# A change to a kernel

A Trainium2 kernel in raw Bass. Each change is traced through the code before it is run; then its result is given, and at the end why.

## The inputs

From the reference program:

~~~python
D_MODEL = 1024
BATCH = 1
SEQ = 512
DEPTH = 1
CHUNK = 64
N_LEFT_CHUNKS = 8
BAND = (N_LEFT_CHUNKS + 1) * CHUNK
A_HEADS = 8
A_HEAD_DIM = 64
A_WIDTH = A_HEADS * A_HEAD_DIM
REL_CLIP = 256
B_HEADS = 8
B_HEAD_DIM = 64
B_WIDTH = B_HEADS * B_HEAD_DIM
IDX_HEADS = 8
IDX_DIM = 32
TOPK_MAX = 256
Q_BLOCK = 128
ROPE_THETA = 500000.0
ROT_DIM_B = B_HEAD_DIM // 4
ROT_DIM_IDX = IDX_DIM // 4
EPS = 1e-6
NEG = -1e30
SPLIT_SIZES = (
    A_WIDTH, A_WIDTH, A_WIDTH, A_WIDTH,
    B_WIDTH, B_HEAD_DIM, B_HEAD_DIM, B_WIDTH,
    IDX_HEADS * IDX_DIM, IDX_DIM, IDX_HEADS,
    D_MODEL, D_MODEL,
)
IN_WIDTH = sum(SPLIT_SIZES)
DEPTH_2 = 2
N_MIXERS = 2
N_A_LAYERS = (DEPTH_2 + 1) // 2
N_B_LAYERS = DEPTH_2 // 2
HG_HEADS = 6
HG_KDIM = 128
HG_VDIM = 128
HG_CHUNK = 64
HG_F = HG_HEADS * HG_KDIM
HG_V = HG_HEADS * HG_VDIM
MLA_HEADS = 6
MLA_Q_LORA = 384
MLA_KV_LORA = 256
MLA_NOPE = 128
MLA_ROPE = 64
MLA_QK = MLA_NOPE + MLA_ROPE
MLA_VDIM = 128
ROPE_THETA_2 = 10000.0
MIX_W = 768
def setup_inputs(seed=0):
    out = dict(first_inputs(seed))
    for name, value in second_inputs(seed + 1).items():
        if name != "x":
            out[name + "_2"] = value
    return out
def setup_inputs(seed=0):
    import zlib
    import numpy as np
    out = dict(_drawn_inputs(seed))
    spreads = {}
    factors = {'norm_gain': 3.452,
     'b_merge': 8.0,
     'rel_bias': 5.569,
     'mix_norm_g_2': 3.402,
     'ffn_norm_g_2': 2.84,
     'mem_norm_g_2': 8.0,
     'mem_q_norm_g_2': 8.0,
     'mem_k_norm_g_2': 8.0,
     'conv_b_2': 2.913,
     'hg_lb_logits_2': 2.902,
     'hg_out_norm_g_2': 4.622,
     'mla_qa_norm_g_2': 8.0,
     'mla_kva_norm_g_2': 8.0,
     'mla_q_norm_g_2': 8.0,
     'mla_k_norm_g_2': 8.0}
    for name, (base, spread) in spreads.items():
        noise = np.random.default_rng([zlib.crc32(name.encode()), seed]).standard_normal(out[name].shape)
        drawn = base * np.exp(spread * noise) if base else spread * noise
        out[name] = __import__('jax').numpy.asarray(drawn.astype(out[name].dtype))
    for name, factor in factors.items():
        out[name] = (out[name] * factor).astype(out[name].dtype)
    return out
~~~

## The kernel

This version passes the check below. Parts that the changes do not touch are left out, as marked.

~~~python
import itertools
from contextlib import ExitStack
import numpy as np
import concourse.bass as bass
from concourse import mybir
F32 = mybir.dt.float32
F32R = mybir.dt.float32r
I32 = mybir.dt.int32
I8 = mybir.dt.int8
ALU = mybir.AluOpType
ACT = mybir.ActivationFunctionType
P = 128
TOK = 512
NT = TOK // P
D = 1024
KD = D // P
# ... lines 17 to 26 left out
MEM = 256
HG = 6
LEVELS = [64, 32, 16, 8, 4, 2, 1]
MLH = 6
# ... lines 31 to 44 left out
class Job:
    def __init__(self, slabs, banks, kts, empties):
        self.slabs, self.banks, self.kts, self.empties = slabs, banks, kts, empties
        self.done = slabs[-1] + 1
    def bank(self, t=0):
        return PLACE[self.banks[t]]
def plan_stream():
    jobs, emptied, place, before, n, u, at_ = {}, [], [], [], 0, 0, 0
    count = {"act": 0, "dve": 0}
    latest = {}
    def add(name, nslab, nbank, kts, who, among=(0, 1, 2, 3)):
        nonlocal n, u, at_
        jobs[name] = Job(list(range(n, n + nslab)), list(range(u, u + nbank)), kts, who)
        n += nslab
        for _ in range(nbank):
            count[who] += 1
            emptied.append((who, count[who]))
            b = among[at_ % len(among)]
            at_ = at_ % len(among) + 1
            place.append(b)
            before.append(latest.get(b))
            latest[b] = u
            u += 1
# ... lines 68 to 77 left out
    at_ = 0
    for k in range(KD):
        add(f"za{k}", 1, 1, KD, "act", (2, 4))
    at_ = 0
# ... lines 82 to 96 left out
    at_ = 0
    for k in range(2):
        add(f"hv{k}", 4, NT, KD, "act", (2, 3, 0, 1))
    for k in range(HG):
        add(f"hg{k}", 1, 1, KD, "dve", (GATE_BANK[k],))
# ... lines 102 to 108 stand in the diff
        for k in range(KD):
            add(f"dn{l}{k}", 3, 1, FF, "dve")
    ffn(0)
    assert at_ % 4 == 0
    for k in range(2):
        add(f"ckv{k}", 1, 1, KD, "dve")
# ... lines 115 to 118 left out
    add("ukn1", 1, 2, 2, "act")
    for k in range(2):
        add(f"qm1{k}", 1, 1, KD, "act")
    add("uqr0", 1, 2, 3, "act")
# ... lines 123 to 130 stand in the diff
JOBS, EMPTIED, PLACE, BEFORE, NSLAB = plan_stream()
NSLAB = -(-(NSLAB + SPLIT) // RING) * RING
SQB = {0: 0, 1: KD}
ACC = {0: 0, 1: KD - 1, **{q: 2 * (KD - 1) + q - 2 for q in range(2, 7)}}
XLB = {0: 0, 1: KD}
LATE = {2: 0, 4: KD, 5: 2 * KD, 6: 3 * KD}
def plan_heads():
    plan, idx, groups = {}, 0, {}
    for group, names, parts, m, nt in (("mk", [f"mk{l}{k}" for l in range(2) for k in range(2)], 1, 2, MEM // P),
# ... lines 140 to 151 left out
HEADS, GROUPS = plan_heads()
def spread_of(name):
    return HEADS[name][0] - 2 * (name[:2] in ("ho", "kn"))
def rooted(q):
    return q - (q > 5)
XTB = XLB
SPREAD_AT = [(4, 4), (5, 4), (5, 6)]
GATE_AT = {0: [1, 2, 4, 5, 7, 7], 5: [0, 1, 1, 2, 2, 3, 4, 5]}
# ... lines 160 to 165 stand in the diff
TURN = (_t1, _t2, float(2 * np.pi - _t1 - _t2))
HALFTURN = 3.1415925
ROUND = 12582912.0
def build(nc, stream, xt_in, memt_in, pars, convp, consts, rope_tabs, toep, masks8, resets, cz_in, pos_in, out):
    with ExitStack() as ctx:
        BASE = 16512
        KB = 1024
        def at(name, shape, kb, dt=F32):
            return nc.alloc_sbuf_tensor_at(name, shape, dt, offset=BASE + int(kb * KB))
        def bank(name):
            return ctx.enter_context(nc.psum_tensor(name, [P, TOK], F32))
        def sem(name):
            return ctx.enter_context(nc.semaphore(name))
# ... lines 179 to 196 left out
        ST = at("ST", [P, 32], 114)
        NR = at("NR", [P, NT, 1], 114.25)
        HR = at("HR", [P, 2, 24, 1], 114.375)
# ... lines 200 to 206 left out
        GA = at("GA", [P, 4, TOK], A0 + 32)
        GB = at("GB", [P, 4, TOK], A0 + 40)
# ... lines 209 to 220 left out
        YAH = at("YAH", [P, 4, TOK], A0 + 0, F32R)
        YAL = at("YAL", [P, 4, TOK], A0 + 8, F32R)
        YBL = at("YBL", [P, 4, TOK], A0 + 16, F32R)
        YBH = at("YBH", [P, 4, TOK], A0 + 24, F32R)
# ... lines 225 to 231 left out
        MKT = [at(f"MKT{l}", [P, 2, MEM], A0 + 84 + 4 * l) for l in range(2)]
        MVT = [at(f"MVT{l}", [P, 2, MEM], A0 + 86 + 4 * l) for l in range(2)]
        YH = at("YH", [P, KD, TOK], A0 + 0, F32R)
        YL = at("YL", [P, KD, TOK], A0 + 16, F32R)
        HB = at("HB", [P, HG, TOK], A0 + 0)
# ... lines 237 to 250 left out
        YH1 = at("YH1", [P, KD, TOK], A0 + 0, F32R)
        YL1 = at("YL1", [P, KD, TOK], A0 + 16, F32R)
        QN = at("QN", [P, MLH, TOK], A0 + 0)
        KN = at("KN", [P, MLH, TOK], A0 + 16)
        QR = at("QR", [P, 3, TOK], A0 + 32)
        KR = at("KR", [P, 3, TOK], A0 + 38)
        MV = at("MV", [P, NT, MLH * P], A0 + 44)
        CQH = at("CQH", [P, 3, TOK], A0 + 44, F32R)
        CQL = at("CQL", [P, 3, TOK], A0 + 50, F32R)
        QM1 = at("QM1", [P, 2, TOK], A0 + 56)
        ANG = at("ANG", [P, 3, TOK], A0 + 0)
        RQM = at("RQM", [P, 16], 114.6875)
        MS = at("MS", [P, 48], 114.8125)
        VAR, EPSV, VKV2, ROOTS, IVAR, EPSQ, EPSM, VSCALE = (MS[:, a:b] for a, b in (
            (0, 4), (4, 8), (8, 16), (16, 24), (24, 28), (28, 32), (32, 36), (36, 40)))
        CKH = at("CKH", [P, 2, TOK], A0 + 72, F32R)
        CKL = at("CKL", [P, 2, TOK], A0 + 76, F32R)
# ... lines 268 to 276 left out
        DBS = ctx.enter_context(nc.psum_tensor("DB", [P, 4, TOK], F32))
        SC = [bank(f"SC{i}") for i in range(2)]
        TB = bank("TB")
        OB = bank("OB")
        DB = [DBS[:, i, :] for i in range(4)] + [TB[:, :]]
        RB = [TB, OB]
        RH = [RS, SB[:, 1, :]]
        LOGIT = (SC[0], SC[1], TB, OB)
        RELU = (SB[:, 0, :], SB[:, 1, :], PB[:, 0, :], PB[:, 1, :])
        SUMS_AT = {"mk": (SC[0], 0), "qm0": (SC[0], 16), "hoa": (TB, 16), "hob": (TB, 32), "hoc": (TB, 40),
# ... lines 287 to 305 left out
        slab_used = sem("slab_used")
        act_emptied = sem("act_emptied")
# ... lines 308 to 336 left out
        qn_sum = sem("qn_sum")
# ... lines 338 to 350 left out
        ilog_done = sem("ilog_done")
        irelu_done = sem("irelu_done")
        iacc_done = sem("iacc_done")
# ... lines 354 to 359 stand in the diff
        pt_done = sem("pt_done")
        pv_done = sem("pv_done")
        o_out = sem("o_out")
# ... lines 363 to 366 left out
        hs_std = sem("hs_std")
        hs_done = sem("hs_done")
# ... lines 369 to 393 left out
        yh_made = sem("yh_made")
        reset_ready = sem("reset_ready")
        out_done = sem("out_done")
# ... lines 397 to 403 stand in the diff
        PROB = (PB[:, 0, :], PB[:, 1, :], PB[:, 2, :], RS[:, :])
        GROUP0 = {"a": 0, "b": 4, "m0": 8, "l": 10, "m1": 10}
        def flipped(s):
            if s["kind"] == "m0":
                return TB[:, :].rearrange("p (e w) -> p e w", e=2), PT[:, 0, :].rearrange("p (e w) -> p e w", e=2)
            return DBS[:, 0:2, 0:s["w"]], PT[:, :, 0:s["w"]]
        def steps_a():
            for p in range(4):
                for i in range(NT):
                    for e in range(2):
# ... lines 414 to 416 left out
                        yield dict(qk=[(QA[r, p, P * i:P * i + P], KA[r, p, 0:w])], w=w,
                                   bias=TP[:, p % 2, e, TOK - w:TOK],
                                   v=[VA[:, s, DH * h:DH * h + DH] for s in range(i + 1)],
                                   bank=OUT2[p % 2], o=OUT2[p % 2][r, P * i:P * i + P], first=(i == 0 and e == 0), last=(i == NT - 1 and e == 1),
                                   kind="a", grp=p)
        def steps_b():
            for p in range(4):
                for i in range(NT):
                    for e in range(2):
                        r = slice(DH * e, DH * e + DH)
                        w = P * (i + 1)
                        off = {1: 0, 2: 256, 3: 640}.get(i, 0)
                        yield dict(qk=[(QB[r, p, P * i:P * i + P], KBT[r, 0:w])], w=w,
                                   bias=CHB if i == 0 else MB[:, off:off + w],
                                   v=[VB[:, s, :] for s in range(i + 1)],
                                   bank=OUT2[p % 2], o=OUT2[p % 2][r, P * i:P * i + P], first=(i == 0 and e == 0), last=(i == NT - 1 and e == 1),
                                   kind="b", grp=p)
        def steps_m(l):
            q = QM if l == 0 else QM1
            for p in range(2):
                for i in range(NT):
                    for e in range(2):
# ... lines 439 to 445 stand in the diff
                                   kind=f"m{l}", grp=p)
        def steps_l():
            for j in range(0, MLH, 2):
                for i in range(NT):
                    for e in range(2):
# ... lines 451 to 457 stand in the diff
                                   bank=OUT2[e], o=OUT2[e][:, P * i:P * i + P], first=(i == 0), last=(i == NT - 1),
# ... lines 459 to 483 stand in the diff
            for k in range(0, KD, 2):
                sp.dma_start(X[:, k, :], xt_in[k]).then_inc(x_in[k], 16)
            sp.dma_start(CONST[:, :, :], consts).then_inc(consts_in, 16)
# ... lines 487 to 492 left out
            with sp.Fori(1, NSLAB // RING) as it:
                for j in range(RING):
                    sp.wait_ge(lo_done, it * RING + (j - RING + 1))
# ... lines 496 to 502 left out
        def _(pool):
            def low(j, n):
                s = j % SPLIT
                pool.wait_ge(hi_done, n + 1)
                nc.gpsimd.tensor_tensor(WL[:, s, :], RAW[:, j, :], WH[:, s, :].bitcast(F32),
                                        ALU.subtract).then_inc(lo_done, 1)
# ... lines 509 to 546 left out
        def _(pe):
# ... lines 548 to 555 left out
            def feature_tiles(name, hi, lo, n=TOK, xready=None, inputs=None):
                job = JOBS[name]
                u = job.banks[0]
                wait_empty(u)
                o = DB[job.bank()][:, 0:n]
                for k in range(job.kts):
                    sl = job.slabs[k // 8]
                    s, c = sl % SPLIT, slice(P * (k % 8), P * (k % 8) + P)
                    if k % 8 == 0:
                        pe.wait_ge(lo_done, sl + 1)
                    if xready is not None:
                        pe.wait_ge(xl_done, xready + k + 1)
                    if inputs is not None:
                        pe.wait_ge(*inputs(k))
                    mm(o, WH[:, s, c], hi(k), start=(k == 0), stop=False)
                    mm(o, WH[:, s, c], lo(k), start=False, stop=False)
                    last = mm(o, WL[:, s, c], hi(k), start=False, stop=(k == job.kts - 1))
                    if k % 8 == 7 or k == job.kts - 1:
                        last.then_inc(slab_used, 1)
                    yield
# ... lines 576 to 595 left out
            def token_job(*args, **kw):
                for _ in token_tiles(*args, **kw):
                    pass
            def token_tiles(name, hi, lo, n, tiles=NT, xready=None):
                job = JOBS[name]
                per = job.kts // len(job.slabs)
                for j, sl in enumerate(job.slabs):
                    pe.wait_ge(lo_done, sl + 1)
                    s = sl % SPLIT
                    for kk in range(per):
                        k = j * per + kk
                        if xready is not None:
                            pe.wait_ge(xl_done, xready + k + 1)
                        for t in range(tiles):
                            if k == 0:
                                wait_empty(job.banks[t])
                            o = DB[job.bank(t)][:, 0:n]
                            c, ts = slice(n * kk, n * kk + n), slice(P * t, P * t + P)
                            mm(o, hi(k)[:, ts], WH[:, s, c], start=(k == 0), stop=False)
                            mm(o, lo(k)[:, ts], WH[:, s, c], start=False, stop=False)
                            last = mm(o, hi(k)[:, ts], WL[:, s, c], start=False, stop=(k == job.kts - 1))
                        if kk == per - 1:
                            last.then_inc(slab_used, 1)
                        yield
# ... lines 620 to 630 left out
            def spread(o, src):
                for t in range(src.shape[-1] // P):
                    last = mm(o[:, P * t:P * t + P], src[:, P * t:P * t + P], IDENT, start=True, stop=True)
# ... lines 634 to 639 left out
                    sum_cols(SC[0], PB[:, 0 if q in SQB else 2, 0:n], ONES[:, 0:1]).then_inc(ss_done, 1)
            def norm_spread(q, n=TOK):
                pe.wait_ge(rs_ready, rooted(q) + 1)
                if q == 3:
# ... lines 644 to 658 stand in the diff
                                if a == len(s["qk"]) - 1:
                                    last.then_inc(qk_done, 1)
                    for _ in range(pieces(k) if beside is not None else 0):
                        next(beside, None)
                    if k >= 3:
                        pair = seg[k - 3]
                        pe.wait_ge(pt_done, pair[0]["g"] // 2 + 1)
                        if pair[0]["first"] and pair[1]["left"]:
                            pe.wait_ge(o_out, pair[1]["left"])
                        nv = len(pair[0]["v"])
                        _, pt = flipped(pair[0])
                        for t in range(nv):
                            for e, s in enumerate(pair):
                                last = mm(s["o"], s["v"][t], pt[:, e, P * t:P * t + P], start=(t == 0), stop=(t == nv - 1))
                        last.then_inc(pv_done, 1)
                    if 2 <= k < n + 2:
                        pair = seg[k - 2]
# ... lines 676 to 681 stand in the diff
                                last = nc.tensor.transpose(tb[:, e, P * t:P * t + P], PROB[s["g"] % 4][:, P * t:P * t + P], IDENT)
                        last.then_inc(tr_done, 1)
            def rotate(r, mat, src, ready):
# ... lines 685 to 687 left out
                mm(RB[r % 2 if r < 8 else 0][:, :], mat, src, start=True, stop=True).then_inc(rot_done, 1)
            def emptied(name, by=act_emptied):
                return by, EMPTIED[JOBS[name].banks[-1]][1]
            def head_sum(group, a, part=0):
                q0, names, m, nt = GROUPS[group]
# ... lines 693 to 699 left out
                if group == "qn":
                    o = bank_[:, c0 + 8 * (a // 2) + (a % 2) * (part == 0):c0 + 8 * (a // 2) + 8]
                    mat = BONES[:, 0:P:DH] if part else mat
                    sum_cols(o, sq, mat, part == 1 and a == 0, part == 0 and a == MLH - 1, 2).then_inc(hs_ss, 1)
                else:
                    sum_cols(o, sq, mat, part == 0, part == len(idxs) - 1).then_inc(hs_ss, 1)
            def head_spread(name, bank_=None):
                q = spread_of(name)
                pe.wait_ge(hs_bc, q + 1)
                if name[:2] == "kn":
                    pe.wait_ge(*((gain_done, 1) if name in ("kn0", "kn1") else (hs_done, HEADS[name][0] - 1)))
                group = name[:2] if name[:2] in GROUPS else name[:3] if name[:3] in GROUPS else name
                n = TOK if group[:2] == "ho" else P * GROUPS[group][3]
                src = HB[:, int(name[2]), :] if group[:2] == "ho" else RH[q % 2]
                if group == "mk":
                    c = slice(MEM * (q % 2), MEM * (q % 2) + MEM)
                    bank_, src = (SC[1], OB)[q // 2][:, c], RH[q // 2][:, c]
                spread(bank_ if bank_ is not None else (SC[1], OB)[q % 2], src[:, 0:n]).then_inc(hs_rb, 1)
# ... lines 718 to 767 left out
            for k in range(KD):
                feature_job(f"o1_{k}", lambda j: MH[:, j, :], lambda j: ML[:, j, :],
                            inputs=(lambda j: (zb_used, j + 1)) if k == 0 else None)
# ... lines 771 to 805 left out
            attention(segments["m0"], [], itertools.chain(*(token_tiles(f"hv{k}", xh, xl, 384) for k in range(2))),
                      lambda k: (0, 2, 2, 2, 2, 2, 2, 1, 1, 1, 1)[k])
# ... lines 808 to 847 left out
            first, second = (feature_tiles(f"wo0{k}", lambda j: YH[:, WO0[j], :],
                                           lambda j: YL[:, YLSLOT[WO0[j]], :] if WO0[j] < HG else YLM[:, WO0[j] - HG, :],
                                           inputs=output_ready) for k in range(2))
# ... lines 851 to 901 left out
            def tail(l, hi, lo, ni, inputs, jobs=range(KD)):
                for k in jobs:
                    feature_job(f"wo{l}{k}", hi, lo, inputs=inputs if k == 0 else None)
                feature_job(f"ua{l}_0", xh, xl, inputs=lambda j: emptied(f"wo{l}{j}", dve_emptied))
                norm_sum(ni)
                for k, _ in enumerate(feature_tiles(f"ub{l}_0", xh, xl)):
                    if k == 3:
                        norm_spread(ni)
                feature_job(f"ua{l}_1", xh, xl)
                feature_job(f"ub{l}_1", xh, xl)
                ja = JOBS[f"ua{l}_0"]
                s0, u0 = ja.slabs[0], ja.banks[0]
                d0 = EMPTIED[u0 - 4][1]
                with pe.Fori(1, FF // 2) as it:
                    for j in range(4):
                        pe.wait_ge(dve_emptied, it * 4 + (d0 + j))
                        pe.wait_ge(lo_done, it * 4 + (s0 + j + 1))
                        s = (s0 + j) % SPLIT
                        for k in range(KD):
                            c = slice(P * k, P * k + P)
                            o = DB[j][:, :]
                            mm(o, WH[:, s, c], xh(k), start=(k == 0), stop=False)
                            mm(o, WH[:, s, c], xl(k), start=False, stop=False)
                            last = mm(o, WL[:, s, c], xh(k), start=False, stop=(k == KD - 1))
                        last.then_inc(slab_used, 1)
                jd = JOBS[f"dn{l}0"]
                s0, u0 = jd.slabs[0], jd.banks[0]
                d0 = EMPTIED[BEFORE[u0]][1]
                with pe.Fori(0, KD // 4) as it:
                    for j in range(4):
                        pe.wait_ge(dve_emptied, it * 4 + (d0 + j))
                        o = DB[j][:, :]
                        for k in range(FF):
                            sl = s0 + 3 * j + k // 8
                            s, c = sl % SPLIT, slice(P * (k % 8), P * (k % 8) + P)
                            if k % 8 == 0:
                                pe.wait_ge(lo_done, it * 12 + (sl + 1))
                            if j == 0:
                                pe.wait_ge(g_done, FF * l + k + 1)
                            mm(o, WH[:, s, c], GH[:, k, :], start=(k == 0), stop=False)
                            mm(o, WH[:, s, c], GL[:, k, :], start=False, stop=False)
                            last = mm(o, WL[:, s, c], GH[:, k, :], start=False, stop=(k == FF - 1))
                            if k % 8 == 7 or k == FF - 1:
                                last.then_inc(slab_used, 1)
                pe.drain().then_inc(arena_free, 1)
# ... lines 947 to 966 left out
            cq, ckv = (lambda j: CQH[:, j, :], lambda j: CQL[:, j, :]), (lambda j: CKH[:, j, :], lambda j: CKL[:, j, :])
            pe.wait_ge(*emptied("ckv1", dve_emptied))
            packed_job("ukn0", [ckv] * 4)
            pe.wait_ge(lat_acc, 2)
            sum_cols(OB[:, 8:12], PB[:, 0, :], ONES[:, 0:1]).then_inc(lat_ss, 1)
# ... lines 972 to 977 left out
            pe.wait_ge(*emptied("cq2", dve_emptied))
# ... lines 979 to 993 left out
            for k in range(2):
                head_sum("qn", k)
# ... lines 996 to 1000 left out
            for k in range(2, 4):
                head_sum("qn", k)
            for k in range(4, 6):
                head_spread(f"kn{k}")
# ... lines 1005 to 1016 stand in the diff
            split_next = [0]
            def high(n, turn=0, turns=0):
                if n >= SPLIT:
                    act.wait_ge(slab_used, turn * turns + (n - SPLIT + 1))
                act.wait_ge(raw_in[n % RING], turn * (16 * turns // RING) + 16 * (n // RING + 1))
                A(WH[:, n % SPLIT, :], RAW[:, n % RING, :], ACT.Copy).then_inc(hi_done, 1)
            def split_past(name):
                while split_next[0] < JOBS[name].done + SPLIT:
                    high(split_next[0])
                    split_next[0] += 1
            def job_ready(name):
                split_past(name)
                act.wait_ge(slab_used, JOBS[name].done)
            def evac(name, dst, func=ACT.Copy, t=0, width=TOK, **kw):
                job_ready(name)
                A(dst, DB[JOBS[name].bank(t)][:, 0:width], func, **kw).then_inc(act_emptied, 1)
            def norm_squares(ni, src, ready, n=TOK, tiles=range(KD)):
                for k in tiles:
# ... lines 1035 to 1037 left out
                    A(SQ[:, k % 2, 0:n] if k else PB[:, 0, 0:n], src(k), ACT.Square).then_inc(sq_done, 1)
            def norm_std(ni, n=TOK):
# ... lines 1040 to 1042 left out
                if ni == 3:
                    act.wait_ge(root_sq, 1)
                    A(ST[:, 12:16], ST[:, 4:8], ACT.Sqrt, scale=1.0 / D, bias=col("eps")).then_inc(std_done, 1)
                    return
                A(NR[:, 0:n // P, 0], SC[0][:, 0:n // P], ACT.Sqrt, scale=1.0 / D, bias=col("eps")).then_inc(std_done, 1)
            def norm_high(ni, n=TOK, halves=None):
                for l, base in halves or ((0, XTB[ni]),):
                    for k in range(KD):
                        act.wait_ge(xt_done, base + k + 1)
                        A(XH[:, k, n * l:n * l + n], TMP[:, k % 2, 0:n], ACT.Copy).then_inc(xh_done, 1)
            def late_tile(k, dk, b, gain, final=None):
# ... lines 1054 to 1056 left out
                if final is not None:
                    A(PB[:, b % 2, :], DB[b][:, :], ACT.Square, scale=final)
                    A(flat(X[:, dk, :]), DB[b][:, :], ACT.Identity, scale=final).then_inc(x_back, 1)
                    return
                A(flat(X[:, dk, :]), DB[b][:, :], ACT.Copy).then_inc(x_back, 1)
# ... lines 1062 to 1064 left out
            def head_square(idx, src, n=TOK):
                if idx >= KN0 + 4:
                    act.wait_ge(hs_ss, idx - 3)
                elif idx >= KN0:
                    act.wait_ge(lat_ss, 2)
                elif idx >= 2:
                    act.wait_ge(hs_ss, idx - 1)
                A(square_at(idx)[:, 0:n], src, ACT.Square).then_inc(hs_sq, 1)
            def group_std(group, scale, eps):
                g, names, m, nt = GROUPS[group]
                act.wait_ge(hs_ss, HEADS[names[-1]][1][-1] + 1)
                if g >= 2:
                    act.wait_ge(hs_bc, {"hoa": 4, "hob": 4, "hoc": 7}[group])
                bank_, c = SUMS_AT[group]
# ... lines 1079 to 1086 stand in the diff
                    if k < n:
                        for s in seg[k]:
                            g = s["g"]
                            act.wait_ge(bm_done, g + 1)
                            if g >= 4:
                                act.wait_ge(tr_done, g // 2 - 1)
                            A(PROB[g % 4][:, 0:s["w"]], SHIFT[g % 4][:, 0:s["w"]], ACT.Exp, scale=s.get("rq", -1.0),
                              bias=ST[:, g % 4:g % 4 + 1], accum_out=ST[:, 8 + g % 4:9 + g % 4]).then_inc(exp_done, 1)
                            if after is not None:
                                after(s)
                    if k >= 1:
                        s = seg[k - 1][0]
                        act.wait_ge(tr_done, s["g"] // 2 + 1)
                        if s["g"]:
# ... lines 1101 to 1106 stand in the diff
            act.wait_ge(one_set, 1)
            A(ST[:, 30:31], ST[:, 31:32], ACT.Sqrt)
            norm_squares(0, lambda k: X[:, k, :], lambda k: act.wait_ge(x_in[k], 16))
            for n in range(SPLIT):
# ... lines 1111 to 1117 left out
            A(SQ[0:72, 1, :], DB[JOBS["vbiw"].bank()][0:72, :], ACT.Copy).then_inc(act_emptied, 1)
            evac("iq0", IQ[:, 0, :])
            act.wait_ge(vb_turned, 1)
            turned = TB[:, :].rearrange("p (t n) -> p t n", n=P)
            A(IW[:, :, :], turned[:, :, DH:DH + IDXH], ACT.Copy, scale=float(IDXH ** -0.5 * IDXD ** -0.5))
            A(VB[:, :, :], turned[:, :, 0:DH], ACT.Copy).then_inc(vb_turned, 1)
# ... lines 1124 to 1152 left out
            def next_bias(s):
                done, at_ = divmod(s["g"] // 2 - 5, 4)
# ... lines 1155 to 1233 left out
            def values(k, tiles=range(NT)):
                for t in tiles:
                    A(HV[:, t, 384 * k:384 * k + 384], DB[JOBS[f"hv{k}"].bank(t)][:, 0:384], ACT.Identity,
                      scale=ST[:, 24 + t:25 + t]).then_inc(act_emptied, 1)
# ... lines 1238 to 1309 left out
            def tail(l, ni):
                for k in range(KD):
                    split_past(f"wo{l}{k}")
                    late_tile(LATE[ni] + k, k, JOBS[f"wo{l}{k}"].bank(), col(f"ffn{l}", k))
                norm_std(ni)
                ja = JOBS[f"ua{l}_0"]
                s0, u0, base = ja.slabs[0], ja.banks[0], FF * l
                with act.Fori(0, FF // 2) as it:
                    for jj in range(2):
                        for e, dst in ((0, SB), (1, PB)):
                            j = 2 * jj + e
                            w = CW[:, l, bass.ds(it * 2 + jj, 1), :].rearrange("p o c -> p (o c)")
                            high(s0 + j + SPLIT, it, 4)
                            if e == 0:
                                act.wait_ge(cv_g, it * 2 + (base + 2 * l + jj + 1))
                            act.wait_ge(scaled, it * 4 + (2 * base + j + 1))
                            A(dst[:, jj, :], DB[j][:, :], ACT.Identity, scale=w[:, 4 * e + 2:4 * e + 3],
                              bias=w[:, 4 * e + 3:4 * e + 4]).then_inc(cv_i, 1)
                        act.wait_ge(dve_emptied, it * 4 + (EMPTIED[u0 + 2 * jj][1]))
                        A(PT[:, jj, :], SB[:, jj, :], ACT.Silu).then_inc(cv_s, 1)
                s0 = JOBS[f"dn{l}0"].slabs[0]
                with act.Fori(0, KD // 4) as it:
                    for j in range(12):
                        high(s0 + j + SPLIT, it, 12)
                        if l == 0 and j % 3 == 2:
                            k, g = it * 4 + (LATE[5] + j // 3), COLS["mix1"][0] + j // 3
                            late_tile(k, bass.ds(it * 4 + j // 3, 1), j // 3, PAR[:, bass.ds(it * 4 + g, 1)])
                split_next[0] = s0 + 3 * KD + SPLIT
# ... lines 1338 to 1377 left out
            def key_factors(*heads):
                for h in heads:
                    q = spread_of(f"kn{h}")
                    act.wait_ge(hs_rb, q - 1)
                    A(RH[q % 2].rearrange("p (t n) -> p t n", n=P) if q % 2 else RS[:, :].rearrange("p (t n) -> p t n", n=P),
                      HR[:, GROUPS["kn"][0] % 2, NT * h:NT * h + NT, :].broadcast_to([P, NT, P]), ACT.Copy).then_inc(hs_bc, 1)
            for k in range(3):
# ... lines 1385 to 1387 left out
                A(QR[:, k, :], b[:, :], ACT.Identity, scale=col("qn", 1)).then_inc(act_emptied, 1)
            kn = HR[:, GROUPS["kn"][0] % 2, 0:24, 0]
            act.wait_ge(kn_sum, 1)
            A(kn, kn, ACT.Sqrt, scale=1.0 / 192).then_inc(kn_std, 1)
            act.wait_ge(qm_sum, 2)
            A(RQM[:, :], RQM[:, :], ACT.Sqrt).then_inc(hs_std, MLH + 2)
# ... lines 1394 to 1396 left out
            for k in range(3):
                for t in range(2):
                    evac(f"uqn{k}", QN[:, 2 * k + t, :], t=t)
                evacuated(f"uqn{k}", 1)
                for h in (2 * k, 2 * k + 1):
                    head_square(HEADS[f"qn{h}"][1][0], QN[:, h, :])
# ... lines 1403 to 1416 stand in the diff
            V = nc.vector
            chain = [0]
            def link(ins):
                chain[0] += 1
                ins.then_inc(dve_chain, 1)
                dve.wait_ge(dve_chain, chain[0])
# ... lines 1423 to 1434 left out
            def norm(ni, srcs, halfway=None):
# ... lines 1436 to 1443 left out
                for a in range(len(srcs) + 1):
                    if a == KD and halfway is not None:
                        halfway()
                    if a < len(srcs):
                        src, gain, _ = srcs[a]
                        if base + a >= 2:
                            dve.wait_ge(xl_done, base + a - 1)
                        V.scalar_tensor_tensor(TMP[:, a % 2, 0:n], src, gain, SC[1][:, 0:n], ALU.mult, ALU.mult).then_inc(xt_done, 1)
# ... lines 1452 to 1458 left out
            def split_out(hi, lo, src, signal=None):
                link(V.tensor_copy(hi, src))
                last = V.tensor_tensor(lo, src, hi.bitcast(F32), ALU.subtract)
# ... lines 1462 to 1472 left out
            def late_low(k, dk, b, gain, sums=((SC[1], SQ),)):
# ... lines 1474 to 1478 left out
                for bank_, sq in sums:
                    last = V.tensor_tensor(bank_[:, :], bank_[:, :], sq[:, b % 2, :], ALU.add)
                last.then_inc(squared, 1)
            def group_roots(group):
                g, names, m, nt = GROUPS[group]
                dve.wait_ge(hs_std, HEADS[names[-1]][0] + 1)
                n = m * nt * len(names)
                link(V.reciprocal(HR[:, g % 2, 0:n, 0], HR[:, g % 2, 0:n, 0]))
            def head_copy(group, a, dst):
# ... lines 1488 to 1490 left out
                V.tensor_copy(dst[:, 0:P * nt].rearrange("p (t n) -> p t n", n=P // m),
                              HR[:, g % 2, c, :].broadcast_to([P, w, P // m])).then_inc(hs_bc, 1)
            def head_root(name, n=TOK):
                q = spread_of(name)
                dve.wait_ge(hs_rb, q - q % 2 + 2 if name[:2] == "mk" else q + 1)
                if name[:2] == "mk":
                    return (SC[1], OB)[q // 2][:, MEM * (q % 2):MEM * (q % 2) + MEM]
                return (SC[1], OB)[q % 2][:, 0:n]
            def group_out(s):
                dve.wait_ge(pv_done, s["g"] // 2 + 1)
                p, src = s["grp"], s["bank"][:, :]
                if s["kind"] in "ab":
                    gate, hi, lo = (GA, YAH, YAL) if s["kind"] == "a" else (GB, YBH, YBL)
                    t = p
# ... lines 1505 to 1512 stand in the diff
                V.tensor_tensor(low, src, hi[:, t, :].bitcast(F32), ALU.subtract).then_inc(o_out, 1)
                if src is not s["bank"]:
                    dve.wait_ge(o_out, s["group"] + 1)
            def attention(seg, beside=None, keep=False):
                n, leaving = len(seg), []
                def normalise(pair):
                    for s in pair:
                        g = s["g"]
                        dve.wait_ge(exp_done, g + 1)
                        V.reciprocal(ST[:, 16 + g % 4:17 + g % 4], ST[:, 8 + g % 4:9 + g % 4]).then_inc(sums_done, 1)
                    for s in pair:
                        g, p = s["g"], PROB[s["g"] % 4][:, 0:s["w"]]
                        dve.wait_ge(sums_done, g + 1)
                        V.tensor_scalar(p, p, ST[:, 16 + g % 4:17 + g % 4], None, ALU.mult).then_inc(nrm_done, 1)
                for k in range(n + 4):
                    for _ in range(4 if beside is not None and k >= 2 else 0):
                        next(beside, None)
                    if 2 <= k < n + 2:
                        normalise(seg[k - 2])
                    if k < n:
                        for s in seg[k]:
# ... lines 1534 to 1549 stand in the diff
                        break
                    while leaving and seg[0][0]["kind"][0] == "m" and next(leaving[0], "left") != "left":
                        pass
                    for _ in range(6 if seg[0][0]["kind"] == "l" else 2):
                        if leaving and next(leaving[0], "left") == "left":
                            leaving.pop(0)
                for group in () if keep else leaving:
                    for _ in group:
                        pass
                dve.wait_ge(tr_done, seg[-1][0]["g"] // 2 + 1)
                return itertools.chain(*leaving)
            V.memset(ST[:, 31:32], 1.0).then_inc(one_set, 1)
# ... lines 1562 to 1569 left out
            V.tensor_tensor(LBC[:, 12:18], lg[2], mx, ALU.subtract).then_inc(lb_e, 1)
# ... lines 1571 to 1577 left out
            link(V.tensor_tensor(GAINQK, col("qn"), col("kn"), ALU.mult))
# ... lines 1579 to 1685 left out
            def query_sums(group):
                dve.wait_ge(hs_ss, HEADS[f"{group}1"][1][0] + 1)
                bank_, c = SUMS_AT[group]
                last = V.tensor_tensor(RQM[:, :].rearrange("p (k t e) -> p k t e", k=2, e=2),
# ... lines 1690 to 1837 left out
            def tail(l, ni, gain):
# ... lines 1839 to 1853 left out
                with dve.Fori(0, FF // 2) as it:
                    for jj in range(2):
                        pair = it * 2 + (base + jj)
# ... lines 1857 to 1968 left out
            qn, c = HR[:, GROUPS["qn"][0] % 2, 0:24, 0], SUMS_AT["qn"][1]
# ... lines 1970 to 1978 left out
def host_layout(inputs):
# ... lines 1980 to 1987 left out
    def feature(name, w):
        t = tiles(w)
        for a, n in enumerate(JOBS[name].slabs):
            part = t[:, 8 * a:8 * a + 8, :]
            stream[n, :, :part.shape[1] * P] = part.reshape(P, -1)
# ... lines 1993 to 1995 left out
    def token(name, w):
        t, slabs = tiles(w), JOBS[name].slabs
        per = t.shape[1] // len(slabs)
        for a, n in enumerate(slabs):
            part = t[:, per * a:per * a + per, :]
# ... lines 2001 to 2006 left out
    feature("ik", np.concatenate([ik] * 4, 1))
    feature("kb", np.concatenate([kb] * 2, 1))
    for name, w in (("qa", qa), ("ka", ka), ("qb", qb), ("ga", ga), ("gb", gb)):
        for k in range(4):
            feature(f"{name}{k}", c(w, k))
    token("va", va)
    for k in range(KD):
        feature(f"za{k}", c(za, k))
        feature(f"zb{k}", c(zb, k))
        packed(f"pab{k}", [c(f["w_branch_a"][0], k), c(f["w_branch_b"][0], k)])
# ... lines 2017 to 2023 stand in the diff
        for k in range(2):
            feature(f"mk{l}{k}", c(kv, k))
        token(f"mv{l}", kv[:, 256:])
        for k in range(FF):
            feature(f"ua{l}_{k}", c(f["w_up_2"][l], k))
            feature(f"ub{l}_{k}", c(f["w_up_2"][l], FF + k))
    for k in range(HG):
        feature(f"hq{k}", c(hgw, k))
        feature(f"hf{k}", c(hgw, HG + k))
        feature(f"hg{k}", c(hgw, 3 * HG + k))
# ... lines 2034 to 2056 left out
    qn, kn = f["mla_q_norm_g_2"][0], f["mla_k_norm_g_2"][0]
# ... lines 2058 to 2084 left out
    part, free = np.arange(P)[:, None], np.arange(P)[None, :]
# ... lines 2086 to 2101 left out
    at_ = 256 + np.minimum(part - c_ + TOK - P, 256)
# ... lines 2103 to 2111 left out
    return dict(stream=stream, xt=xt, memt=memt, pars=pars, convp=convp, consts=consts, rope=rope_tabs,
                toep=toep, masks8=masks8, resets=resets, cz=cz, pos=f["positions_2"][0].astype(np.int32))
def kernel(**inputs):
# ... lines 2115 to 2118 left out
    for name, a in host_layout(inputs).items():
        a = np.ascontiguousarray(a)
        arrays[f"in_{name}_dram"] = a
        args.append(nc.dram_tensor(f"in_{name}_dram", a.shape, mybir.dt.from_np(a.dtype), kind="ExternalInput").ap())
# ... lines 2123 to 2127 left out
~~~

## The check

Each version is built for the chip and then run in the instruction-level simulator with its race detector on. The run must end, and the outputs must be finite and agree with the reference within bounds. A version can fail by a data race, a semaphore race, a deadlock, NaN or inf, wrong values, a read of memory that it has not written, or a refusal by the build. The simulator fills memory that was never written with NaN and refuses most reads of bytes that still belong to an earlier tile.

## Change 1, to the kernel above

~~~diff
--- before.py
+++ after.py
@@ -102,7 +102,7 @@
     at_ = 0
     def ffn(l):
         for k in range(KD):
-            add(f"wo{l}{k}", 1, 1, KD, "dve", (0, 1, 2, 3) if l else (2, 3, 0, 1))
+            add(f"wo{l}{k}", 1, 1, KD, "dve", (2, 3, 0, 1))
         for k in range(FF):
             add(f"ua{l}_{k}", 1, 1, KD, "dve")
             add(f"ub{l}_{k}", 1, 1, KD, "dve")
@@ -123,8 +123,9 @@
     add("uqr1", 1, 1, 3, "act")
     for k in range(3):
         add(f"uqn{k}", 1, 2, 3, "act")
-    for k in range(2):
-        add(f"uv{k}", 1, NT, 2, "act")
+    add("uv0", 1, NT, 2, "act")
+    at_ = 0
+    add("uv1", 1, NT, 2, "act", (4, 3, 0, 1))
     at_ = 0
     ffn(1)
     return jobs, emptied, place, before, n
@@ -160,6 +161,7 @@
 CROSSED = {(0, 1): 0, (1, 2): 1, (2, 3): 2, (0, 2): 3, (1, 3): 4, (0, 3): 5}
 YLSLOT = [0, 6, 2, 3, 4, 5]
 LATENT_OUT = [11, 12, 14, 15, 16, 17, 13, 18]
+WO1 = [0, 1, 6, 2, 3, 4, 5, 7]
 WO0 = [6, 7, 0, 1, 2, 3, 4, 5]
 _t1 = 6.28125
 _t2 = float(np.round((2 * np.pi - _t1) * 2 ** 20) / 2 ** 20)
@@ -354,6 +356,8 @@
         qk_done = sem("qk_done")
         bm_done = sem("bm_done")
         exp_done = sem("exp_done")
+        score_read = sem("score_read")
+        o_high = sem("o_high")
         sums_done = sem("sums_done")
         nrm_done = sem("nrm_done")
         tr_done = sem("tr_done")
@@ -397,7 +401,7 @@
         OUT2 = (OB, DB[3])
         EX = (DB[2], DB[3])
         HOUT = (OB[:, :], OB[:, :], DB[0], SC[0][:, :], SC[1][:, :], OB[:, :])
-        MOUT = ((OB, OB), (TB, DB[2]))
+        MOUT = ((OB, OB), (TB, TB))
         SCORE = {"ab": (SC[0], SC[1]), "m0": (SC[0], SC[1]),
                  "lm": (SC[0], SC[1])}
         SHIFT = (SB[:, 0, :], SB[:, 1, :], SQ[:, 0, :], SQ[:, 1, :])
@@ -439,7 +443,7 @@
                         r = slice(DH * e, DH * e + DH)
                         h = 2 * p + e
                         c = 8 * p + 2 * i + e
-                        yield dict(rq=RQM[:, c:c + 1], qk=[(q[r, p, P * i:P * i + P], MKT[l][r, p, :])], w=MEM,
+                        yield dict(rq=RQM[:, c:c + 1], both=RQM[:, c - e:c - e + 2], qk=[(q[r, p, P * i:P * i + P], MKT[l][r, p, :])], w=MEM,
                                    bias=CZ[:, 0:MEM],
                                    v=[MVT[l][:, s, DH * h:DH * h + DH] for s in range(2)],
                                    bank=MOUT[l][p], o=MOUT[l][p][r, P * i:P * i + P], first=(i == 0 and e == 0), last=(i == NT - 1 and e == 1),
@@ -451,7 +455,8 @@
                         h, r = j + e, HALF[e]
                         w = P * (i + 1)
                         c = 8 * (h // 2) + 2 * i + h % 2
-                        yield dict(rq=HR[:, GROUPS["qn"][0] % 2, c, :], qk=[(QN[:, h, P * i:P * i + P], KN[:, h, 0:w]),
+                        yield dict(rq=HR[:, GROUPS["qn"][0] % 2, c, :],
+                                   both=HR[:, GROUPS["qn"][0] % 2, c - e:c - e + 2, 0], qk=[(QN[:, h, P * i:P * i + P], KN[:, h, 0:w]),
                                        (QR[r, h // 2, P * i:P * i + P], KR[r, h // 2, 0:w])], w=w,
                                    bias=CZ[:, TOK - w:TOK],
                                    v=[MV[:, s, P * h:P * h + P] for s in range(i + 1)],
@@ -459,25 +464,31 @@
                                    kind="l", grp=h)
         def steps_lm():
             latent, memory_ = list(steps_l()), list(steps_m(1))
+            yield from memory_[0:4]
             for j in range(3):
-                yield from memory_[4 * j:4 * j + 4]
-                yield from latent[8 * j:8 * j + 8]
-            yield from memory_[12:16]
+                yield from latent[8 * j:8 * j + 6]
+                yield from memory_[4 * j + 4:4 * j + 6]
+                yield from latent[8 * j + 6:8 * j + 8]
+                yield from memory_[4 * j + 6:4 * j + 8]
         segments, g = {}, 0
         for name, it in (("ab", list(steps_a()) + list(steps_b())), ("m0", list(steps_m(0))),
                          ("lm", list(steps_lm()))):
             for s in it:
                 s["g"], s["group"] = g, GROUP0[s["kind"]] + s["grp"]
-                s["score"] = SCORE[name][g % len(SCORE[name])]
-                s["scored"] = g - g % 2 + 2 - len(SCORE[name])
+                s["score"] = SCORE[name][g % 2]
+                if s["kind"] == "m1":
+                    s["score"] = DB[2][:, MEM * (g % 2):MEM * (g % 2) + MEM]
+                earlier = [r["g"] for r in it if r.get("g", g) < g - g % 2 and (name != "lm" or r["kind"] == s["kind"])]
+                s["scored"] = max(earlier, default=-1) + 1
                 g += 1
             two, first_group = name == "ab", it[0]["group"]
             for s in it:
                 if name == "lm":
-                    s["left"] = {3: 12, 5: 15}.get(s["grp"], 0) if s["kind"] == "l" else 0
+                    s["left"] = {3: 12, 5: 15}.get(s["grp"], 0) if s["kind"] == "l" else 13 * s["grp"]
                 else:
                     s["left"] = s["group"] - (two and s["group"] > first_group)
             segments[name] = list(zip(it[0::2], it[1::2]))
+        SCALED0 = segments["m0"][0][0]["g"]
         block = ctx.enter_context(nc.Block())
         @block.sync
         def _(sp):
@@ -644,15 +655,20 @@
                     spread(OB, TMP[:, 0, 0:n]).then_inc(rs_spread, 1)
                 else:
                     spread(SC[1], RS[:, 0:n]).then_inc(rs_spread, 1)
-            def attention(seg, banks_read, beside=None, pieces=lambda k: 2 * (k >= 2)):
+            def attention(seg, banks_read, beside=None, pieces=lambda k: 2 * (k >= 2), turned=()):
                 n = len(seg)
                 for wait in banks_read:
                     pe.wait_ge(*wait)
                 for k in range(n + 3):
                     if k < n:
                         pair = seg[k]
-                        if pair[0]["scored"] > 0:
+                        if pair[0]["scored"] and "rq" in pair[0]:
+                            pe.wait_ge(score_read, pair[0]["scored"] - SCALED0)
+                        elif pair[0]["scored"]:
                             pe.wait_ge(bm_done, pair[0]["scored"])
+                        if k == 2 and turned:
+                            pe.wait_ge(qn_sum, 1)
+                            pe.wait_ge(hs_done, HEADS["kn5"][0] + 1)
                         for a in range(len(pair[0]["qk"])):
                             for s in pair:
                                 last = mm(s["score"][:, 0:s["w"]], *s["qk"][a], start=(a == 0), stop=(a == len(s["qk"]) - 1))
@@ -676,6 +692,8 @@
                         if pair[0]["g"]:
                             pe.wait_ge(pt_done, pair[0]["g"] // 2)
                         tb, _ = flipped(pair[0])
+                        for wait in turned if k == 2 else ():
+                            pe.wait_ge(*wait)
                         for e, s in enumerate(pair):
                             pe.wait_ge(nrm_done, s["g"] + 1)
                             for t in range(s["w"] // P):
@@ -1005,12 +1023,21 @@
             token_job("uv0", *ckv, 384)
             for k in range(4, 6):
                 head_sum("qn", k)
-            token_job("uv1", *ckv, 384)
-            pe.wait_ge(hs_std, HEADS["qn5"][0] + 1)
+            values = token_tiles("uv1", *ckv, 384)
+            next(values)
             pe.wait_ge(roped, 12)
-            pe.wait_ge(hs_done, HEADS["kn5"][0] + 1)
-            attention(segments["lm"], [emptied("uv1")])
-            tail(1, lambda j: YH1[:, j, :], lambda j: YL1[:, j, :], 6, lambda j: (o_out, LATENT_OUT[j]))
+            def latent_out(part):
+                return lambda j: part[:, WO1[j], :]
+            def output_begun():
+                pe.wait_ge(score_read, segments["lm"][-1][1]["g"] + 1 - SCALED0)
+                yield from feature_tiles("wo10", latent_out(YH1), latent_out(YL1),
+                                         inputs=lambda j: (o_out, LATENT_OUT[WO1[j]]))
+            n, output = len(segments["lm"]), output_begun()
+            attention(segments["lm"], [emptied("uv0")], itertools.chain(values, output),
+                      lambda k: 1 if k == 0 else 2 * (k > n), [emptied("uv1")])
+            for _ in output:
+                pass
+            tail(1, latent_out(YH1), latent_out(YL1), 6, None, range(1, KD))
         @block.scalar
         def _(act):
             A = nc.scalar.activation
@@ -1079,8 +1106,13 @@
                 n = m * nt * len(names)
                 A(HR[:, g % 2, 0:n, 0], bank_[:, c:c + n], ACT.Sqrt, scale=scale,
                   bias=col("eps", eps)).then_inc(hs_std, len(names))
-            def attention(seg, after=None, ending=None):
+            def attention(seg, after=None, ending=None, outputs=False):
                 n = len(seg)
+                def high_out(pair):
+                    for s in pair:
+                        if s["last"]:
+                            act.wait_ge(pv_done, s["g"] // 2 + 1)
+                            A(YH1[:, s["grp"] + 6 * (s["kind"] == "m1"), :], s["bank"][:, :], ACT.Copy).then_inc(o_high, 1)
                 for k in range(n + 1):
                     if k == n and ending is not None:
                         ending()
@@ -1101,6 +1133,10 @@
                             act.wait_ge(pv_done, s["g"] // 2)
                         tb, pt = flipped(s)
                         A(pt, tb, ACT.Copy).then_inc(pt_done, 1)
+                    if outputs and k >= 2:
+                        high_out(seg[k - 2])
+                if outputs:
+                    high_out(seg[n - 1])
             for k in range(1, KD, 2):
                 act.dma_start(X[:, k, :], xt_in[k]).then_inc(x_in[k], 16)
             act.dma_start(PAR[:, :], pars).then_inc(consts_in, 16)
@@ -1403,14 +1439,22 @@
                 if k < 2:
                     key_factors(2 * k + 2, 2 * k + 3)
             act.wait_ge(kv_std, 1)
-            for k in range(2):
-                if k:
-                    qn = HR[:, GROUPS["qn"][0] % 2, 0:24, 0]
-                    act.wait_ge(qn_sum, 1)
-                    A(qn, qn, ACT.Sqrt).then_inc(hs_std, MLH)
+            def head_values(k):
+                act.wait_ge(slab_used, JOBS[f"uv{k}"].done)
                 for t in range(NT):
-                    evac(f"uv{k}", MV[:, t, 384 * k:384 * k + 384], ACT.Identity, t=t, width=384, scale=VSCALE[:, t:t + 1])
-            attention(segments["lm"])
+                    A(MV[:, t, 384 * k:384 * k + 384], DB[JOBS[f"uv{k}"].bank(t)][:, 0:384], ACT.Identity,
+                      scale=VSCALE[:, t:t + 1]).then_inc(act_emptied, 1)
+            head_values(0)
+            split_past("uv0")
+            qn = HR[:, GROUPS["qn"][0] % 2, 0:24, 0]
+            act.wait_ge(qn_sum, 1)
+            A(qn, qn, ACT.Sqrt).then_inc(hs_std, MLH)
+            def last_values(s):
+                if s is segments["lm"][0][1]:
+                    head_values(1)
+                if s is segments["lm"][2][1]:
+                    split_past("uv1")
+            attention(segments["lm"], last_values, outputs=True)
             tail(1, 6)
         @block.vector
         def _(dve):
@@ -1505,8 +1549,13 @@
                     link(V.tensor_tensor(TMP[:, 0, :], src, gate[:, p, :], ALU.mult))
                     src = TMP[:, 0, :]
                     yield
+                elif s["kind"] == "m0":
+                    hi, lo, t = YH, YL, 6 + p
                 else:
-                    hi, lo, t = {"m0": (YH, YL, 6 + p), "m1": (YH1, YL1, 6 + p), "l": (YH1, YL1, p)}[s["kind"]]
+                    t = p + 6 * (s["kind"] == "m1")
+                    dve.wait_ge(o_high, LATENT_OUT[t] - 10)
+                    V.tensor_tensor(YL1[:, t, :], src, YH1[:, t, :].bitcast(F32), ALU.subtract).then_inc(o_out, 1)
+                    return
                 link(V.tensor_copy(hi[:, t, :], src))
                 yield
                 low = YLM[:, p, :] if s["kind"] == "m0" else lo[:, t, :]
@@ -1534,16 +1583,17 @@
                             g = s["g"]
                             if s["kind"] == "a" and s["first"]:
                                 dve.wait_ge(toep_in[s["grp"] % 2], 16 * (1 + s["grp"] // 2))
-                            dve.wait_ge(qk_done, g + 1)
+                            dve.wait_ge(qk_done, seg[k][1]["g"] + 1 if s["kind"] == "m1" else g + 1)
                             if g >= 4:
                                 dve.wait_ge(exp_done, g - 3)
                             least = ST[:, g % 4:g % 4 + 1]
                             last = V.tensor_tensor_reduce(out=SHIFT[g % 4][:, 0:s["w"]], in0=s["score"][:, 0:s["w"]], in1=s["bias"],
                                                           scale=-1.0, scalar=3.0e38, op0=ALU.add, op1=ALU.min, accum_out=least)
-                            if "rq" in s:
-                                link(last)
-                                last = V.tensor_scalar(least, least, s["rq"], -1.0, ALU.mult, ALU.mult)
-                            last.then_inc(bm_done, 1)
+                            last.then_inc(score_read if "rq" in s else bm_done, 1)
+                        if "rq" in s:
+                            dve.wait_ge(score_read, s["g"] + 1 - SCALED0)
+                            least = ST[:, s["g"] % 4 - 1:s["g"] % 4 + 1]
+                            V.scalar_tensor_tensor(least, least, -1.0, s["both"], ALU.mult, ALU.mult).then_inc(bm_done, 2)
                     if k >= 4:
                         leaving += [group_out(s) for s in seg[k - 4] if s["last"]]
                     if keep and k == n + 3:
@@ -2017,7 +2067,7 @@
         feature(f"o1_{k}", c(f["w_out"][0], k))
         for l in range(2):
             w = c(f["w_out_2"][l], k).reshape(KD, P, P)
-            feature(f"wo{l}{k}", (w if l else w[WO0]).reshape(D, P))
+            feature(f"wo{l}{k}", w[WO1 if l else WO0].reshape(D, P))
             feature(f"dn{l}{k}", c(f["w_down_2"][l], k))
     for l in range(2):
         kv = f["w_mem_kv_2"][l]
~~~

### Trace

1. The hunks, in order.
 - `ffn(1)` takes banks (2,3,0,1), and `uv1` takes (4,3,0,1), where place 4 is TB.
 - `WO1` is added, a permutation of the output tiles; semaphores `score_read` and `o_high` are added.
 - `MOUT[1]` becomes (TB, TB).
 - `both` is added to the m and l steps; `steps_lm` is reordered; m1 scores move to the halves of DB[2]; `scored` and `left` are recomputed; `SCALED0` is new.
 - PE attention gets `score_read` waits and `turned`; the `uv1` and `wo10` jobs run beside attention.
 - ACT writes YH1 in `high_out`; `head_values` replaces the evacs.
 - DVE `group_out` writes only YL1 for l and m1, and the scaling of `least` is one op per pair.
 - The host permutes `wo1` by `WO1`.

2. Bank plan. `at_` runs 0, then 1..4. Eight `wo1` jobs land on 2,3,0,1,2,3,0,1 and leave `at_`=4, so `ua1_0` gets `among[0]`, bank 0, as `DB[j]` in the Fori loops needs. This matches layer 0. `uv1` has four banks, t=0..3 → TB, DB3, DB0, DB1, and DB2 stays out of it. The host uses `w[WO1]` and PE reads `part[:, WO1[j], :]`, so the contraction agrees.

3. The lm pairs by index: 0 m0, 1 m1, 2 l0, 3 l1, 4 l2, 5 m2, 6 l3, 7 m3, 8 l4, 9 l5, 10 l6, 11 m4, 12 l7, 13 m5, 14 l8, 15 l9, 16 l10, 17 m6, 18 l11, 19 m7. Group ends come at pairs 6 (heads 0,1), 7 (memory 0), 12 (2,3), 18 (4,5), 19 (memory 1). With `o_out` at 10 beforehand, the counts are 11,12,13,14,15,16,17,18. `LATENT_OUT` [11,12,14,15,16,17,13,18] agrees, and `LATENT_OUT[t] - 10` gives `o_high` 1,2,4,5,6,7,3,8. ACT visits pairs in the same order.

4. `scored`. Segment ab gets g of the pair start, as before. The first m0 pair now has 0, where it formerly waited for `bm_done` 64. Could it overwrite unread ab scores? PE's last ab PV waited for `pt_done`, ACT issued that copy after the last exp, and that exp waited for `bm_done`. Closed. In m0, pair k waits for `score_read` 2k. In lm, g starts at 80 and `SCALED0` is 64; l and m1 each look back to their own kind. Pair 5 (m2, g=90) waits for g=83, count 84-64=20, which DVE reaches in program order. Pair 8 (l4) waits for pair 6. The bank each reuses is the one read.

5. DB2 shared by two halves. Two matmuls start in one bank, but each is a complete start-and-stop product in its own columns, so the bit clear loses no sum. DVE waits for `seg[k][1]["g"] + 1`, so PE has left the bank before the read. The first DB2 write is behind `emptied("uv0")`.

6. The `least` op. `s` after the loop is the odd step, so `ST[:, g%4-1:g%4+1]` is 0:2 or 2:4. `both` is [P,2] from RQM or HR with c-e even. The wait on `score_read` `s["g"]+1-64` covers both reductions, which the Trainium skill's Vector engine page requires because the same engine does not order a read after a write. `bm_done` rises by 2, keeping g+1 valid. The sign and factor are unchanged.

7. First trips of lm on PE. `next(values)` issues k=0 of `uv1`; k=0 of attention does QK for pair 0 and the second `uv1` piece, raising `slab_used`. ACT runs pair 0's exps, then `head_values(1)`. PE's k=2 transposes into DB0/DB1 wait for `emptied("uv1")`, and TB's first PV is at k=3. MV is complete before the first l PV at k=5. SC0/SC1 are first written at k=2 after `qn_sum` and `hs_done` of kn5. No cycle appears.

8. Slabs. `head_values(0)` lacks `split_past`, but the uqn2 evac already split SPLIT slabs ahead. `split_past("uv0")` then covers `uv1` and, for SPLIT at least 2, `wo10`. Closed.

9. Does `uv1` t=0 hit live TB data? `wait_empty` for place 4 looks back to the `hg0` job, while `rotate` with r≥8 also writes TB, and `pe.wait_ge(roped, 12)` stands after `next(values)`. The cover must come from earlier PE waits: the kn spreads wait for `hs_done`, a DVE count, and the qn sums for ACT squares. The rotate calls and the DVE rope order are left out, so neither an exposure nor a cover can be read. This remains the open point.

10. Middle trips. Pair 8's PV (PE k=11) needs `o_out` 12; DVE appends heads 0,1 at k=10 and drains both then: the `while` finishes the first, one `next` pops it, the second `next` runs the other to `return`. Pair 11 (k=14) needs 13, DVE k=11. Pair 14 (k=17) needs 15, DVE k=16. ACT's `high_out(seg[12])` at k=14 waits for pair 12's PV at PE k=15, whose QK needs only DVE k=14. TB's second memory group is thus held until memory 0 is out.

11. Overlays. YH1 and QN both begin at A0+0, so YH1[t] covers QN[t]; YL1 and KN share A0+16. ACT writes YH1[t] after `pv_done` of head t's last pair, so its QKs are over. YH1[6], [7] lie past QN's 12 KB. DVE subtracts after `o_high`, and PE reads after `o_out`.

12. Last trips. `pieces` is 2 at k=21 and 22. At 21, `output_begun` waits for all `score_read`, then writes DB2 with tiles 0,1 (`o_out` 11, 12). At 22, tiles 6,2 need 13, 14, available since DVE k=16. The remaining tiles 3,4,5,7 follow the last PV, needing 15..18. `wo11` in DB3 comes after `o_out` 18, so head 5's output has been read. The tail starts at k=1 with `inputs` unused.

13. The semaphore counts, permutation, overlays and bank reuse that can be followed all close. The riskiest new access is the early TB write by `uv1`; its later readers are closed by `emptied("uv1")` in `turned`, and its earlier rope use rests on lines left out. No fault is shown on the printed lines, so the forecast is a pass, with a TB race as the main alternative.

Verdict before the run: it passes the check (chance of passing: 73 in 100).

### Result

The version failed with a data race.

~~~text
PsumBankConflict: PSUM bank conflict (core 0): PE WRITE(DB) and the earlier PE WRITE(DB) both use PSUM bank 2, partitions 0-31, and nothing orders them: the earlier instruction is PE instruction #5462 and engine PE is only synchronized with PE instructions through #5441. PSUM collision: two Tensor Engine matmuls from different row tiles (stationary operands at SBUF partitions 0 and 64, tiling mode 64x128) write the same PSUM bank quadrant (partitions 0-127 and 0-127) without ordering. The PE array runs different row tiles of one tiling mode concurrently; on trn2 this is NRT error 1004 (PSUM_COLLISION) at 4 or more fp32 columns per matmul and silently wrong sums at 1-2 columns.
Prior Instruction I-5767 :  PE Matmult wait:S[act_emptied]>=92 out=[dt.float32@DB_set+1024:[[2048, 128], [1, 256]]] in=[dt.float32@MKT1_102_set:[[512, 64], [1, 256]], dt.float32@QM1_130_set:[[1024, 64], [1, 128]]] start_tensor_calc=True stop_tensor_calc=True tile_size=(64, 128) tile_position=(0, 0)  update:S[qk_done]++1
Current Instruction I-5768 :  PE Matmult out=[dt.float32@DB_set+1280:[[2048, 128], [1, 256]]] in=[dt.float32@MKT1_102_set+32768:[[512, 64], [1, 256]], dt.float32@QM1_130_set+65536:[[1024, 64], [1, 128]]] start_tensor_calc=True stop_tensor_calc=True tile_size=(64, 128) tile_position=(64, 0)  update:S[qk_done]++1
~~~

## Trying a fix

The message names two memory score matmuls, I-5767 and I-5768. Both write DB's bank 2: the first at byte 1024, its stationary operand at SBUF partition 0 and tile position (0, 0); the second at byte 1280, at partition 64 and tile position (64, 0). In `steps_m`, `r = slice(DH * e, DH * e + DH)` chooses these row tiles. The changed line `s["score"] = DB[2][:, MEM * (g % 2):MEM * (g % 2) + MEM]` puts both in one bank; `SCORE` gave them SC0 and SC1. The PE loop issues them with no wait between. Step 5 cleared only the written bits; disjoint columns do not prevent a collision between row tiles. The second must wait for the first's completion. Moving one elsewhere is no option: transposes hold DB0 and DB1, latent scores SC0 and SC1, outputs OB, DB3 and TB. Latent and `m0` pairs keep separate score banks.

~~~diff
--- before.py
+++ after.py
@@ -672,4 +672,6 @@
                         for a in range(len(pair[0]["qk"])):
                             for s in pair:
+                                if s["kind"] == "m1" and s is pair[1]:
+                                    pe.wait_ge(qk_done, s["g"])
                                 last = mm(s["score"][:, 0:s["w"]], *s["qk"][a], start=(a == 0), stop=(a == len(s["qk"]) - 1))
                                 if a == len(s["qk"]) - 1:
~~~

Each step raises `qk_done` once, so waiting for the odd step's `g` counts its even partner and every earlier step. That partner is already issued and needs nothing later, so no cycle arises; later increments follow the wait. The next memory pair is ordered by `score_read`, and `wo10` also waits for it. The main risk is a second fault further into the interleaved segment, in the output handoffs or in left-out lines around the early `uv1` and `wo10` work. Chance of passing: 84 in 100.

The patched version passed the check.

The run confirms the wait: it cures the collision, though the patched version was not run on a chip. It keeps a memory pair's two score matmuls from overlapping and leaves the rest of the change in place. The cause's "at byte 1024" and 1280 are fp32 element offsets. "Moving one elsewhere is no option" is too strong: before the change, memory scores used `SC[0]` and `SC[1]`. Step 5 also ordered the vector engine's read.

## Why change 1 failed

The deciding rule is on the Trainium skill's PSUM page: different row tiles may not write one bank quadrant at the same time, and software must order them. Before the change, even and odd `g` used `SC[0]` and `SC[1]`, separate banks, which protected the pair. A chip would be harmed: with 256 columns per matmul, the page gives error 1004.

The trace in hindsight. Step 5 reached the right bank and asked the wrong question. It wrote "Two matmuls start in one bank, but each is a complete start-and-stop product in its own columns, so the bit clear loses no sum." That settles the written bits, and its next sentence settles the vector engine's read. Neither looks at where the operands start, which is what `r = slice(DH * e, DH * e + DH)` decides.

Step 13 then said that the bank reuse that can be followed closes, which was false for `DB[2]`, and that no fault is shown on the printed lines, which was false too: the `r` slices and the `DB[2]` score line are both printed. Its alternative, the early `uv1` write to TB from step 9, is another place; the patched version keeps it and the check did not object. The counts in steps 3, 4 and 10 stand on a recount.

To carry over. When a change moves two matmul outputs into one PSUM bank, check the start partitions of their operands: if they form different row tiles of one tiling mode and the outputs share a quadrant, disjoint columns and issue order are not enough, and a completion wait or an explicit drain must stand between them.
